# A change to a kernel

A Trainium2 kernel in raw Bass. Each change is traced through the code before it is run; then its result is given, and at the end why.

## The inputs

From the reference program:

~~~python
D_MODEL = 1024
BATCH = 1
SEQ = 4096
DEPTH = 1
DEC_BATCH = 8
DEC_SEQ = 16
PAST_LEN = 1024
CHUNK = 64
SSD_WIDTH = D_MODEL // 2
SSD_HEAD_DIM = 64
SSD_HEADS = SSD_WIDTH // SSD_HEAD_DIM
SSD_GROUPS = 2
SSD_HEADS_PER_GROUP = SSD_HEADS // SSD_GROUPS
SSD_STATE = 128
CONV_WIDTH = 4
CONV_DIM = SSD_WIDTH + 2 * SSD_GROUPS * SSD_STATE
GMLP_WIDTH = D_MODEL - SSD_WIDTH
GMLP_GROUPS = 8
GMLP_GROUP_DIM = GMLP_WIDTH // GMLP_GROUPS
GMLP_CHUNK = 128
IN_PROJ = SSD_WIDTH + CONV_DIM + SSD_HEADS + 2 * GMLP_WIDTH
N_EXPERT_GROUPS = 4
EXPERTS_PER_GROUP = 8
N_EXPERTS = N_EXPERT_GROUPS * EXPERTS_PER_GROUP
TOP_K_IN_GROUP = 2
D_EXPERT = 256
MOE_BLOCK = 128
EPS = 1e-6
kernel_name = "hybrid_ssd_gmlp_hmoe_stream_step"
~~~

The reference program's inputs, by name, type and shape:

~~~text
x_prompt: float32 [1, 4096, 1024]
x_sample: float32 [8, 16, 1024]
cache_conv: float32 [1, 8, 3, 1024]
state_ssm: float32 [1, 8, 8, 64, 128]
norm1_g: float32 [1, 1024]
w_in: float32 [1, 1024, 2568]
conv_w: float32 [1, 4, 1024]
conv_b: float32 [1, 1024]
dt_bias: float32 [1, 8]
a_log: float32 [1, 8]
d_skip: float32 [1, 8]
ssm_norm_g: float32 [1, 512]
ln_v_g: float32 [1, 512]
ln_v_b: float32 [1, 512]
w_spatial: float32 [1, 8, 128, 128]
b_spatial: float32 [1, 8, 128]
w_out: float32 [1, 1024, 1024]
norm2_g: float32 [1, 1024]
w_router_group: float32 [1, 1024, 4]
b_router_group: float32 [1, 4]
w_router_expert: float32 [1, 1024, 32]
b_router_expert: float32 [1, 32]
w_gate: float32 [1, 32, 1024, 256]
w_up: float32 [1, 32, 1024, 256]
w_down: float32 [1, 32, 256, 1024]
final_norm_g: float32 [1024]
~~~

## The kernel

This version passes the check below. Parts that the changes do not touch are left out, as marked.

~~~python
from contextlib import ExitStack
import concourse.bass as bass
from concourse import mybir
F32 = mybir.dt.float32
I32 = mybir.dt.int32
U32 = mybir.dt.uint32
ALU = mybir.AluOpType
ACT = mybir.ActivationFunctionType
AX = mybir.AxisListType
P = 128
D = 1024
KD = D // P
SEQ = 4096
NP = SEQ // P
NT = NP + 1
T = NT * P
SB, SL = 8, 16
H, HD = 8, 64
G, N = 2, 128
W = H * HD
CD = W + 2 * G * N
CB = CD // P
CW = 4
INP = W + CD + H + 2 * W
COL_Z, COL_X, COL_DT, COL_GU, COL_GV = 0, W, W + CD, W + CD + H, W + CD + H + W
NG, EG = 4, 8
NE = NG * EG
DE = 256
NR = NG + NE
R_G1, R_CBIAS, R_CW = 0, KD, KD + CB
R_BSP = R_CW + CW * CB
R_SG = R_BSP + H
R_BSS = R_SG + W // P
NROW = R_BSS + H
N_ROWS = 6
N_CONST = 3 + 2 + 3 + 2 + 1
W_GROUPS = ((COL_X, 512), (COL_X + 512, 512 + H), (COL_GU, 512), (COL_GV, 512), (COL_Z, 512))
NINIT = NE * T // P // 8
NBLK = 2 * T // P + NE
EPS = 1e-6
ARTANH = (2.000000007681758, 0.6666632164140268, 0.40024595229739224, 0.27965157758356346, 0.28157778304302755)
BIG = 1e30
class Steps:
    def __init__(self, eng, sem, fence=lambda n, k: None):
        self.eng, self.sem, self.base, self.n, self.fence = eng, sem, 0, 0, fence
    def inc(self, ins):
        self.n += 1
        ins.then_inc(self.sem, 1)
    def wait(self):
        self.eng.wait_ge(self.sem, self.base + self.n)
        self.fence(self.base, 0)
    def link(self, ins):
        self.inc(ins)
        self.wait()
    def loop_begin(self, per_turn):
        self.before, self.per_turn = self.base + self.n, per_turn
    def loop_at(self, turn):
        self.base, self.n = turn * self.per_turn + self.before, 0
    def loop_end(self, turns):
        assert self.n == self.per_turn, (self.n, self.per_turn)
        self.base, self.n = self.before + turns * self.per_turn, 0
def after(eng, sem, n):
    if isinstance(n, int) and n <= 0:
        return
    eng.wait_ge(sem, n)
DVE_TURN, POOL_TURN = 100, 32
GB = 4
WSLOTS = 4
def build(nc, x_prompt, x_sample, cache_conv, state_ssm, norm1_g, w_in, conv_w, conv_b, dt_bias, a_log,
# ... lines 70 to 73 left out
    with ctx:
        def sb(name, shape, dt=F32):
            return ctx.enter_context(nc.sbuf_tensor(name, shape, dt))
        def ps(name, shape):
            return ctx.enter_context(nc.psum_tensor(name, shape, F32))
        def sem(name):
            return ctx.enter_context(nc.semaphore(name))
        x2_d = nc.dram_tensor("x2_rows", [T + P, D], F32).ap()
        h2_d = nc.dram_tensor("h2_rows", [T + P, D], F32).ap()
        slot_d = nc.dram_tensor("slot_tokens", [NE * T + P, 2], F32).ap()
        W_IN = KD * INP
        ARENA = W_IN + KD * D
        arena = sb("arena", [P, ARENA])
# ... lines 87 to 97 left out
        neg_half = sb("neg_half", [P, 2])
        tok_id = sb("tok_id", [P, 1])
        g2_b = sb("g2_b", [P, D])
        lng_b = sb("lng_b", [P, W])
        lnb_b = sb("lnb_b", [P, W])
# ... lines 103 to 111 left out
        x_res = [sb(f"x_res{u}", [P, D]) for u in range(2)]
        hT = [sb(f"hT{u}", [P, KD, P]) for u in range(2)]
        xbc = sb("xbc", [P, CD])
        xT = sb("xT", [P, CB, P + CW - 1])
# ... lines 116 to 118 left out
        gu = [sb("gu", [P, W])] * 2
# ... lines 120 to 130 left out
        h2 = sb("h2", [P, D])
# ... lines 132 to 142 left out
        sq = sb("sq", [P, 4])
        rs = sb("rs", [P, 8])
# ... lines 145 to 154 left out
        slots_f = slots[:, :].bitcast(F32)
        spare = sb("spare", [P, 4])
# ... lines 157 to 161 left out
        tok_i = sb("tok_i", [P, P], I32)
        wt = sb("wt", [P, P])
        hb2 = [gv[:, 0:DE], gv[:, DE:2 * DE]]
        PB = [ps(f"PB{u}", [P, 512]) for u in range(2)]
        TB = [ps(f"TB{u}", [P, 4, P]) for u in range(2)]
        SS = ps("SS", [P, 2, 512])
        YB = ps("YB", [P, 512])
        MB = ps("MB", [P, 512])
# ... lines 170 to 174 left out
        names = """consts w_scaled eout_a cols_full cols_out ws_full ws_out
# ... lines 176 to 184 left out
            smp_zero smp_cache_T smp_cache_out smp_ws_T smp_ws_out smp_st_T smp_st_out smp_masks smp_dec_full
            smp_dec_out smp_new stateT_full stateT_out
            tab_cols tab_rows rows_ready lists_T lists_out tables gx_T gx_out0 gx_out1 gu_full silu_out hb_ready hbT_full hbT_out
            dn_full dn_out0 dn_out1 fin_sq fin_r fin_out""".split()
        s = {n: sem(n) for n in names}
        x_loaded = [sem(f"x_loaded{u}") for u in range(2)]
        res_loaded = [sem(f"res_loaded{u}") for u in range(2)]
# ... lines 192 to 194 left out
        x2_stored, h2_stored = sem("x2_stored"), sem("h2_stored")
        convp_stored, convs_stored, ssm_stored = (sem(n) for n in ("convp_stored", "convs_stored", "ssm_stored"))
        smp_loaded = sem("smp_loaded")
        w_loaded, wd_loaded = sem("w_loaded"), sem("wd_loaded")
        lists_loaded = sem("lists_loaded")
        gathered = [sem(f"gathered{n}") for n in range(GB)]
        added = sem("added")
        fx_loaded = [sem(f"fx_loaded{r}") for r in range(4)]
        fy_stored = [sem(f"fy_stored{u}") for u in range(2)]
        gf_loaded, pool_fin, slots_set = (sem(n) for n in ("gf_loaded", "pool_fin", "slots_set"))
        dve_step, pool_step = sem("dve_step"), sem("pool_step")
        x_tiles = x_prompt.rearrange("a (t p) d -> (a t) p d", p=P)
        y_tiles = y_prompt.rearrange("a (t p) d -> (a t) p d", p=P)
        x2_tiles = x2_d.rearrange("(t p) d -> t p d", p=P)
        h2_tiles = h2_d.rearrange("(t p) d -> t p d", p=P)
        def at_tile(tiles, t):
            if isinstance(t, int):
                return tiles[t, :, :]
            return tiles[bass.ds(t, 1), :, :].rearrange("a p d -> (a p) d")
        def input_tile(t):
            if isinstance(t, int) and t == NP:
                return x_sample.rearrange("b l d -> (b l) d")
            return at_tile(x_tiles, t)
        used = [0]
        def take(n):
            used[0] += n
            assert used[0] <= ARENA, used[0]
            return arena[:, used[0] - n:used[0]]
        CMW = SB * (P + SL)
# ... lines 224 to 234 left out
        used[0] = 0
        WSLOT = KD * 2 * DE + 2 * D
        SLOT_AT = [(k + WSLOTS - 1) % WSLOTS * WSLOT for k in range(WSLOTS)]
        SLOT = [arena[:, a:a + WSLOT] for a in SLOT_AT]
        assert sample_end <= SLOT_AT[0], sample_end
        FB = 4
        x_row = [take(D) for _ in range(FB)]
        used[0] = WSLOTS * WSLOT
        gf_b = take(D)
        fin_o = [take(D) for _ in range(2)]
        fin_s = take(D)
        def half(b):
            return slice(4 * b, 4 * b + 4)
        def flat(ap):
            return ap.rearrange("p a b -> p (a b)")
        class Turn:
# ... lines 251 to 257 left out
        def over_tiles(eng, turn, steps=None, per_turn=0):
# ... lines 259 to 279 left out
        def block_of(t):
            return lambda c: t[:, c * P:(c + 1) * P]
# ... lines 282 to 404 left out
        def pe_sample_setup(pe):
            pe.wait_ge(smp_loaded, 16 * (SB + 2))
            pe.wait_ge(s["state_ready"], NP + 1)
            R = SB * (CW - 1)
# ... lines 409 to 546 left out
        def act_x2sq(act, i, j, u):
            act.wait_ge(s["x2_half"], 2 * (i + 1))
            after(act, h2_stored, 16 * i)
            after(act, s["h2T_full"], 2 * i)
            nc.scalar.activation(h2[:, :], x_res[u][:, :], ACT.Square, accum_out=sq[:, 1:2]).then_inc(s["x2sq_ready"], 1)
        def act_xsq(act, j, u):
            act.wait_ge(x_loaded[u], 16 * (j + 1))
            nc.scalar.activation(flat(hT[u][:, :, :]), x_in[u][:, :], ACT.Square, accum_out=sq[:, 0:1]).then_inc(s["xsq_ready"], 1)
        def act_xT(act, t, u):
            for b in range(2):
                act.wait_ge(s["xT_full"], 2 * t + 1 + b)
                nc.scalar.activation(hT[u][:, half(b), :], TB[b][:, :, :], ACT.Copy).then_inc(s["xT_out"], 1)
        def act_h2T(act, i):
            for b in range(2):
                act.wait_ge(s["h2T_full"], 2 * i - 1 + b)
                nc.scalar.activation(tT[:, half(b), :], TB[b][:, :, :], ACT.Copy).then_inc(s["h2T_out"], 1)
        def act_sample_setup(act):
            R = SB * (CW - 1)
# ... lines 565 to 580 left out
        def act_phase1(act):
            for u in range(2):
                if u == 1:
                    act.wait_ge(s["xr_ready"], 1)
                act_xsq(act, 0, u)
                act_xT(act, u, u)
            act.wait_ge(s["proj0"], 1)
            nc.scalar.activation(xbc[:, 0:512], PB[0][:, :], ACT.Copy).then_inc(s["xbc0_out"], 1)
            act.wait_ge(s["proj1"], 1)
            nc.scalar.activation(xbc[:, 512:], PB[1][:, :], ACT.Copy).then_inc(s["xbc1_out"], 1)
            act.wait_ge(s["proj_gu"], 1)
            nc.scalar.activation(gu[0][:, :], PB[0][:, :], ACT.Gelu_apprx_tanh).then_inc(s["gu_out"], 1)
            act.wait_ge(s["proj_gv"], 1)
            nc.scalar.activation(gv[:, :], PB[1][:, :], ACT.Gelu_apprx_tanh).then_inc(s["gv_out"], 1)
            act.wait_ge(const_loaded, 16 * N_CONST)
            nc.scalar.activation(aneg_b[:, :], alog_b, ACT.Exp).then_inc(s["eout_a"], 1)
            act.wait_ge(s["dtneg_ready"], 1)
            nc.scalar.activation(dtw[:, 2, :], dtw[:, 1, :], ACT.Exp).then_inc(s["dtexp_ready"], 1)
            act.wait_ge(s["proj_z"], 1)
            nc.scalar.activation(zz[0][:, :], PB[1][:, :], ACT.Copy).then_inc(s["z_out"], 1)
            over_tiles(act, lambda tn: act_turn(act, tn))
        V = nc.vector
        def per_head(ap):
            return ap.rearrange("p (h a) -> p h a", a=1).broadcast_to([P, H, HD])
        def heads(ap):
            return ap.rearrange("p (h d) -> p h d", h=H)
# ... lines 607 to 706 left out
        def over(mask, n):
            return mask[:, :].rearrange("p (a t) -> p a t", a=1).broadcast_to([P, n, P])
        def dve_scale_x(dve, t, u):
            dve.wait_ge(s["xr_ready"], t + 1)
            V.tensor_scalar(x_in[u][:, :], x_in[u][:, :], rs[:, 0:1], None, ALU.mult).then_inc(s["x_scaled"], 1)
# ... lines 712 to 753 left out
        def dve_slots(dve, st, i):
# ... lines 755 to 769 left out
            st.link(V.scalar_tensor_tensor(out=rt[:, 1:2], in0=k2, scalar=float(T), in1=p2, op0=ALU.mult, op1=ALU.add))
            after(dve, scattered, 32 * (i - 1))
            st.inc(V.tensor_scalar(slots[:, 0:2], rt[:, 0:2], float(NE * T), None, ALU.add))
            for k, weight in enumerate((w1, w2)):
                st.inc(V.tensor_copy(slots_f[:, 2 + 2 * k:3 + 2 * k], tok_id[:, :]))
                st.inc(V.tensor_copy(slots_f[:, 3 + 2 * k:4 + 2 * k], weight))
            st.wait()
            V.tensor_scalar(tok_id[:, :], tok_id[:, :], float(P), None, ALU.add).then_inc(s["slots_ready"], 1)
            dve.wait_ge(s["slots_ready"], i)
        def dve_sample_masks(dve, st):
# ... lines 780 to 800 left out
        def dve_phase1(dve):
            st = Steps(dve, dve_step)
            V.memset(xT[:, :, 0:CW - 1], 0.0).then_inc(s["halo_saved"], 1)
            st.inc(V.memset(carry[:, :], 0.0))
            V.memset(state[:, :], 0.0).then_inc(s["state_ready"], 1)
            dve_scale_x(dve, 0, 0)
            dve_scale_x(dve, 1, 1)
            dve.wait_ge(s["cols_full"], 1)
            V.tensor_copy(cols[:, :], MB[:, 0:NROW]).then_inc(s["cols_out"], 1)
            dve.wait_ge(s["consts"], 1)
            st.link(V.tensor_scalar(place_i, place_i, P - 1, None, ALU.bitwise_and))
            V.tensor_scalar(slot_init[:, :, 0], place_i, float(T), None, ALU.add).then_inc(slots_set, 1)
            dve.wait_ge(s["cols_out"], 1)
            for g, (c, n) in enumerate(W_GROUPS):
                dve.wait_ge(win_loaded[g], 16)
                for k in range(KD):
                    ins = V.tensor_scalar(w_in_sb[:, k, c:c + n], w_in_sb[:, k, c:c + n], cols[:, R_G1 + k:R_G1 + k + 1], None, ALU.mult)
                ins.then_inc(s["w_scaled"], 1)
            dve.wait_ge(s["eout_a"], 1)
            st.link(V.tensor_scalar(aneg_b[:, :], aneg_b[:, :], -1.0, None, ALU.mult))
            dve_dt(dve, st, 0)
            dve_v(dve, st, 0)
            dve.wait_ge(s["ws_full"], 1)
            for b in range(2):
                V.tensor_tensor(wsT[:, half(b), :], SS[:, b, :].rearrange("p (h t) -> p h t", h=4), over(tri, 4),
                                ALU.mult).then_inc(s["ws_out"], 1)
            dve.wait_ge(wout_loaded, 16)
            for k in range(W // P):
                ins = V.tensor_scalar(w_out_sb[:, k, :], w_out_sb[:, k, :], cols[:, R_SG + k:R_SG + k + 1], None, ALU.mult)
            ins.then_inc(s["w_scaled"], 1)
            over_tiles(dve, lambda tn: dve_turn(dve, st, tn), st, DVE_TURN)
            return st
        def fence(n, k):
            if not isinstance(n, int):
                nc.gpsimd.tensor_tensor(spare[:, k:k + 1], neg_half[:, 0:1], neg_half[:, 0:1], ALU.mult)
        def root(pool, st, out, in_, scale, n):
            st.link(nc.gpsimd.tensor_scalar(out, in_, scale, EPS, ALU.mult, ALU.add))
            return nc.gpsimd.tensor_tensor(out, out, neg_half[:, 0:n], ALU.pow)
# ... lines 839 to 864 left out
        def pool_v(pool, st, t):
            pool.wait_ge(s["bn_ready"], t + 1)
            fence(t, 1)
            root(pool, st, rs[:, 4:5], mv[:, 1:2], 1.0, 1).then_inc(s["vr_ready"], 1)
# ... lines 869 to 896 left out
        def pool_phase1(pool):
            g = nc.gpsimd
            st = Steps(pool, pool_step, fence)
            def select(out, in_, op, fill, base, pattern, mult):
                st.link(g.affine_select(out=out, in_=in_, compare_op=op, fill=fill, base=base, pattern=pattern,
                                        channel_multiplier=mult))
            st.inc(g.memset(neg_half[:], -0.5))
            st.inc(g.memset(ident[:], 0.0))
            st.inc(g.memset(ones[:], 1.0))
            st.inc(g.memset(row_s[:], 1.0))
            st.link(g.memset(slot_init[:], 0))
            select(ident[:], ident[:], ALU.not_equal, 1.0, 0, [[-1, P]], 1)
            select(tri[:], ones[:], ALU.is_ge, 0.0, 0, [[1, P]], -1)
            select(stri[:], ones[:], ALU.is_gt, 0.0, 0, [[1, P]], -1)
            q_of = blk_s[:].rearrange("p (q l) -> p q l", q=SB)
            select(row_s[:], row_s[:], ALU.is_ge, 0.0, 0, [[-SL, SB]], 1)
            select(row_s[:], row_s[:], ALU.is_ge, 0.0, SL - 1, [[SL, SB]], -1)
            select(q_of, ones[:].rearrange("p (q l) -> p q l", q=SB), ALU.is_ge, 0.0, 0, [[-SL, SB], [0, SL]], 1)
            select(q_of, q_of, ALU.is_ge, 0.0, SL - 1, [[SL, SB], [0, SL]], -1)
            st.link(g.tensor_tensor(tri_s[:], tri[:], blk_s[:], ALU.mult))
            st.inc(g.iota(iota_i[:, 0:NG], pattern=[[1, NG]], base=-NG, channel_multiplier=0))
            st.inc(g.iota(iota_i[:, NG:NR], pattern=[[1, NE]], base=-NE, channel_multiplier=0))
            st.inc(g.iota(place_i, pattern=[[1, NINIT]], base=0, channel_multiplier=NINIT % P))
            st.link(g.iota(iota_i[:, NR:NR + 1], pattern=[[1, 1]], base=0, channel_multiplier=1))
            st.inc(g.tensor_copy(iota_g[:], iota_i[:, 0:NG]))
            st.inc(g.tensor_copy(iota_e[:], iota_i[:, NG:NR]))
            st.inc(g.tensor_copy(tok0[:], iota_i[:, NR:NR + 1]))
            g.tensor_copy(tok_id[:], iota_i[:, NR:NR + 1]).then_inc(s["consts"], 1)
            for t in range(2):
                pool.wait_ge(s["xsq_ready"], t + 1)
                if t == 1:
                    pool.wait_ge(s["x_scaled"], 1)
                root(pool, st, rs[:, 0:1], sq[:, 0:1], 1.0 / D, 1).then_inc(s["xr_ready"], 1)
            pool_dt(pool, st, 0)
            pool_v(pool, st, 0)
            over_tiles(pool, lambda tn: pool_turn(pool, st, tn), st, POOL_TURN)
            return st
        def sp_turn(sp, tn):
# ... lines 935 to 939 left out
            if tn.prev:
                sp.wait_ge(s["h2_ready"], i)
                sp.dma_start(at_tile(x2_tiles, i - 1), x_res[v][:, :]).then_inc(x2_stored, 16)
                sp.dma_start(at_tile(h2_tiles, i - 1), h2[:, :]).then_inc(h2_stored, 16)
            if tn.end:
                sp.dma_start(at_tile(x2_tiles, NT), x_res[v][:, :]).then_inc(x2_stored, 16)
                sp.dma_start(at_tile(h2_tiles, NT), h2[:, :]).then_inc(h2_stored, 16)
            if tn.next:
                after(sp, x2_stored, 16 * i)
                sp.dma_start(x_res[v][:, :], input_tile(i + 1)).then_inc(res_loaded[v], 16)
            if isinstance(i, int) and i == NP - 1:
                sp.wait_ge(s["xbc1_out"], NP)
                sp.dma_start(conv_prompt[0, 0, :, :], xbc[P - CW + 1:, :]).then_inc(convp_stored, 16)
                sp.wait_ge(s["dt_done"], NT)
                sp.dma_start(cache_sb[0:SB * (CW - 1), :], cache_conv.rearrange("a q l c -> (a q l) c")).then_inc(smp_loaded, 16)
# ... lines 955 to 965 left out
        def store_states(sp):
            sp.wait_ge(s["smp_new"], 8)
            sp.dma_start(ssm_sample.rearrange("a q (b h) d n -> (h d) (a q) b n", b=4), st_old).then_inc(ssm_stored, 16)
            sp.wait_ge(s["stateT_out"], 1)
            sp.dma_start(ssm_prompt.rearrange("a q (b h) d n -> (h d) (a q b) n", b=4),
                         tmp[:, :].rearrange("p (b n) -> p b n", b=4)).then_inc(ssm_stored, 16)
# ... lines 972 to 974 left out
            def small(dst, src, loaded=const_loaded):
                sp.dma_start(dst, src).then_inc(loaded, 16)
                count[loaded] += 1
# ... lines 978 to 1009 left out
        TAB_SLOT, TAB_NTH, TAB_EXPERT, TAB_PEND = 0, 1, 2, 3
        hTb = xdt[:, 0:2 * P].rearrange("p (k t) -> p k t", k=2)
        silu_g = [ycat[:, 0:DE], ycat[:, DE:2 * DE]]
        YBv = YB[:, 0:2 * P].rearrange("p (k t) -> p k t", k=2)
        list_rows = h2[:, 0:2 * P]
        g_buf = [x_in[0][:, :], x_in[1][:, :], flat(xc[:, :, :]), flat(dec[:, :, :])]
        y_buf = [x_res[0][:, :], x_res[1][:, :], flat(tT[:, :, :]), flat(wsT[:, :, :])]
        SURE = 2 * T // P // 2
        PAIRS = NBLK // 2
        def entry(eng, row, at, low, high):
            return eng.value_load(tab[0:1, row, at:at + 1], min_val=low, max_val=high)
        def pairs_used(eng):
            return eng.value_load(misc[0:1, 0:1], min_val=SURE, max_val=PAIRS)
        def over_pairs(eng, step):
            used = pairs_used(eng)
            for j in range(PAIRS):
                if j < SURE:
                    step(2 * j)
                    step(2 * j + 1)
                else:
                    with eng.If(j < used):
                        step(2 * j)
                        step(2 * j + 1)
            return used
        def dve_tables(dve, st):
# ... lines 1035 to 1077 left out
            dve.wait_ge(s["tab_rows"], 1)
            V.tensor_copy(tab[0:1, :, :], MB[0:1, :].rearrange("p (a b) -> p a b", a=4)).then_inc(s["tables"], 1)
            dve.wait_ge(s["lists_T"], 1)
            V.tensor_copy(tok_i[:, :], PB[1][:, 0:P]).then_inc(s["lists_out"], 1)
            V.tensor_copy(wt[:, :], PB[1][:, P:2 * P]).then_inc(s["lists_out"], 1)
        def load_row(sp, q, r):
            sp.dma_start(x_row[r], at_tile(x2_tiles, FB * q + r)).then_inc(fx_loaded[r], 16)
        def sp_phase2(sp):
            def of(x, e):
                return x[0, e, :, :] if isinstance(e, int) else x[0, bass.ds(e, 1), :, :].rearrange("a k n -> (a k) n")
            def load_gate_up(e, slot):
                gup = SLOT[slot][:, 0:KD * 2 * DE].rearrange("p (k n) -> p k n", k=KD)
                sp.dma_start(gup[:, :, 0:DE], of(w_gate, e).rearrange("(k p) n -> p k n", p=P)).then_inc(w_loaded, 16)
                sp.dma_start(gup[:, :, DE:], of(w_up, e).rearrange("(k p) n -> p k n", p=P)).then_inc(w_loaded, 16)
            def load_down(e, slot):
                dn = SLOT[slot][:, KD * 2 * DE:].rearrange("p (k n) -> p k n", k=2)
                sp.dma_start(dn, of(w_down, e).rearrange("(k p) n -> p k n", p=P)).then_inc(w_loaded, 16)
            sp.wait_ge(s["x2_half"], 2 * NT)
            load_gate_up(0, 0)
            load_down(0, 0)
            store_states(sp)
            sp.wait_ge(s["tables"], 1)
            sp.wait_ge(ssm_stored, 32)
            experts = sp.value_load(misc[0:1, 1:2], min_val=1, max_val=NE)
            for k in range(1, NE):
                with sp.If(k < experts):
                    expert = entry(sp, TAB_EXPERT, k, 0, NE - 1)
                    sp.wait_ge(w_loaded, 48 * k)
                    if k >= WSLOTS:
                        before = entry(sp, TAB_PEND, k - WSLOTS, 1, NBLK + 1)
                        sp.wait_ge(s["gu_full"], before)
                        load_gate_up(expert, k % WSLOTS)
                        sp.wait_ge(s["dn_full"], before)
                        load_down(expert, k % WSLOTS)
                    else:
                        load_gate_up(expert, k)
                        load_down(expert, k)
            sp.dma_start(gf_b, final_norm_g.rearrange("(a n) -> a n", a=1).broadcast_to([P, D])).then_inc(gf_loaded, 16)
        def pool_phase2(pool):
            pool.wait_ge(s["rows_ready"], 1)
            pool.wait_ge(scattered, 32 * NT)
            pool.wait_ge(h2_stored, 16 * (NT + 1))
            nc.gpsimd.indirect_dma_start(out=list_rows, out_offset=None, in_=slot_d.rearrange("(r n) a -> r (n a)", n=P),
                                         in_offset=bass.IndirectOffsetOnAxis(ap=row_i[:, 0:1], axis=0)).then_inc(lists_loaded, 16)
            pool.wait_ge(s["lists_out"], 2)
            pool.wait_ge(s["tables"], 1)
            def gather(b):
                n = b % GB
                after(pool, s["gx_T"], 2 * (b - GB + 1))
                nc.gpsimd.indirect_dma_start(out=g_buf[n], out_offset=None, in_=h2_d[:, :],
                                             in_offset=bass.IndirectOffsetOnAxis(ap=tok_i[:, b:b + 1], axis=0)).then_inc(gathered[n], 16)
            def step(b):
                gather(b + 3)
                after(pool, added, 16 * b)
                for k in range(2):
                    pool.wait_ge(s[f"dn_out{k}"], b + 1)
                nc.gpsimd.indirect_dma_start(out=x2_d[:, :], in_=y_buf[b % GB], in_offset=None, compute_op=ALU.add,
                                             out_offset=bass.IndirectOffsetOnAxis(ap=tok_i[:, b:b + 1], axis=0)).then_inc(added, 16)
                if b % 2 and b // 2 >= SURE - 1:
                    pool.wait_ge(gathered[(b + 3) % GB], 16 * ((b + 3) // GB + 1))
            for n in range(3):
                gather(n)
            return over_pairs(pool, step)
        def pe_rows(pe, b):
            pe.wait_ge(gathered[b % GB], 16 * (b // GB + 1))
            for k in range(2):
                after(pe, s[f"gx_out{k}"], b)
                for c in range(4):
                    mm = nc.tensor.transpose(TB[k][:, c, :], g_buf[b % GB][:, (4 * k + c) * P:(4 * k + c + 1) * P], ident[:])
                mm.then_inc(s["gx_T"], 1)
        def pe_gate_up(pe, b):
            u = b % 2
            slot = entry(pe, TAB_SLOT, b, 0, SLOT_AT[0])
            pe.wait_ge(w_loaded, entry(pe, TAB_NTH, b, 1, NE) * 48)
            for k in range(2):
                pe.wait_ge(s[f"gx_out{k}"], b + 1)
            after(pe, s["hb_ready"], b - 1)
            for k in range(KD):
                mm = nc.tensor.matmul(PB[u][:, :], hT[u][:, k, :], arena[:, bass.ds(slot + k * 2 * DE, 2 * DE)],
                                      start=k == 0, stop=k == KD - 1)
            mm.then_inc(s["gu_full"], 1)
# ... lines 1159 to 1168 left out
        def pe_phase2(pe):
# ... lines 1170 to 1175 left out
            def step(b):
                u = b % 2
                pe_gate_up(pe, b + 1)
                slot = entry(pe, TAB_SLOT, b, 0, SLOT_AT[0])
                pe.wait_ge(s["hb_ready"], b + 1)
                after(pe, s["hbT_out"], b)
                for k in range(2):
                    mm = nc.tensor.transpose(YBv[:, k, :], hb2[u][:, k * P:(k + 1) * P], ident[:])
                mm.then_inc(s["hbT_full"], 1)
                pe_rows(pe, b + 2)
                pe.wait_ge(s["hbT_out"], b + 1)
                for n in range(2):
                    after(pe, s[f"dn_out{n}"], b)
                    for k in range(2):
                        mm = nc.tensor.matmul(SS[:, n, :], hTb[:, k, :],
                                              arena[:, bass.ds(slot + KD * 2 * DE + k * D + n * 512, 512)],
                                              start=k == 0, stop=k == 1)
                mm.then_inc(s["dn_full"], 1)
            pe_rows(pe, 0)
            pe_rows(pe, 1)
            pe_gate_up(pe, 0)
            over_pairs(pe, step)
        def act_phase2(act):
            act.wait_ge(x2_stored, 16 * (NT + 1))
            act.wait_ge(s["lists_out"], 2)
            act.wait_ge(s["tables"], 1)
            def rows0(b):
                u = b % 2
                act.wait_ge(s["gx_T"], 2 * b + 1)
                after(act, s["gu_full"], b)
                nc.scalar.activation(hT[u][:, half(0), :], TB[0][:, :, :], ACT.Copy).then_inc(s["gx_out0"], 1)
            def silu(b):
                u = b % 2
                act.wait_ge(s["gu_full"], b + 2)
                after(act, s["hb_ready"], b - 1)
                nc.scalar.activation(silu_g[u], PB[u][:, 0:DE], ACT.Silu).then_inc(s["silu_out"], 1)
            def step(b):
                act.wait_ge(s["hbT_full"], b + 1)
                after(act, s["dn_full"], b + 1)
                nc.scalar.activation(hTb, YBv, ACT.Copy).then_inc(s["hbT_out"], 1)
                silu(b + 1)
                rows0(b + 2)
                act.wait_ge(s["dn_full"], b + 2)
                after(act, added, 16 * (b - GB + 1))
                nc.scalar.activation(y_buf[b % GB][:, 0:512], SS[:, 0, :], ACT.Copy, scale=wt[:, b:b + 1]).then_inc(s["dn_out0"], 1)
            rows0(0)
            rows0(1)
            silu(0)
            return over_pairs(act, step)
        def dve_phase2(dve, st):
            def rows1(b):
                u = b % 2
                dve.wait_ge(s["gx_T"], 2 * b + 2)
                after(dve, s["gu_full"], b)
                V.tensor_copy(hT[u][:, half(1), :], TB[1][:, :, :]).then_inc(s["gx_out1"], 1)
            def gate(b):
                u = b % 2
                dve.wait_ge(s["silu_out"], b + 1)
                after(dve, s["hbT_full"], b - 1)
                V.tensor_tensor(hb2[u], silu_g[u], PB[u][:, DE:], ALU.mult).then_inc(s["hb_ready"], 1)
            def step(b):
                gate(b + 1)
                rows1(b + 2)
                dve.wait_ge(s["dn_full"], b + 2)
                after(dve, added, 16 * (b - GB + 1))
                V.tensor_scalar(y_buf[b % GB][:, 512:], SS[:, 1, :], wt[:, b:b + 1], None, ALU.mult).then_inc(s["dn_out1"], 1)
            dve.wait_ge(x2_stored, 16 * (NT + 1))
            dve.wait_ge(convs_stored, 16 * CW)
            dve.wait_ge(s["tables"], 1)
            rows1(0)
            rows1(1)
            gate(0)
            return over_pairs(dve, step)
        LAST = NP // FB
        def over_out(eng, turn):
            for r in range(FB):
                turn(0, r)
            with eng.Fori(1, LAST - 1) as q:
                for r in range(FB):
                    turn(q, r)
            for t in range(NP - FB, NT):
                turn(t // FB, t % FB)
        def whole(eng, used):
            eng.wait_ge(s["gx_T"], 4 * used + 4)
            eng.wait_ge(s["dn_full"], 2 * used + 1)
        def sp_phase3(sp):
            used = pairs_used(sp)
            sp.wait_ge(added, 32 * used)
            whole(sp, used)
            for r in range(FB):
                load_row(sp, 0, r)
            def turn(q, r):
                t = FB * q + r
                sp.wait_ge(s["fin_out"], t + 1)
                known = isinstance(t, int)
                out = y_sample.rearrange("b l d -> (b l) d") if known and t == NP else at_tile(y_tiles, t)
                sp.dma_start(out, fin_o[r % 2]).then_inc(fy_stored[r % 2], 16)
                if not known or t + FB <= NP:
                    load_row(sp, q + 1, r)
            over_out(sp, turn)
            for u in range(2):
                sp.wait_ge(fy_stored[u], 16 * (NP // 2 + 1 - u))
            for sm, n in ((convp_stored, 1), (convs_stored, CW), (ssm_stored, 2), (x2_stored, NT + 1), (h2_stored, NT + 1)):
                sp.wait_ge(sm, 16 * n)
        def pool_phase3(pool, used):
            def turn(q, r):
                t = FB * q + r
                o = r % 2
                pool.wait_ge(s["fin_sq"], t + 1)
                after(pool, s["fin_out"], t - 1)
                fence(t, 2)
                nc.gpsimd.tensor_scalar(rs[:, o:o + 1], sq[:, o:o + 1], 1.0 / D, EPS, ALU.mult, ALU.add).then_inc(pool_fin, 1)
                pool.wait_ge(pool_fin, t + 1)
                nc.gpsimd.tensor_tensor(rs[:, o:o + 1], rs[:, o:o + 1], neg_half[:, 0:1], ALU.pow).then_inc(s["fin_r"], 1)
            fence(used, 3)
            over_out(pool, turn)
        def act_phase3(act, used):
            def turn(q, r):
                t = FB * q + r
                act.wait_ge(fx_loaded[r], 16 * (q + 1))
                after(act, s["fin_r"], t - 1)
                after(act, s["fin_sq"], t)
                nc.scalar.activation(fin_s, x_row[r], ACT.Square, accum_out=sq[:, r % 2:r % 2 + 1]).then_inc(s["fin_sq"], 1)
            over_out(act, turn)
        def dve_phase3(dve, used):
            def turn(q, r):
                t = FB * q + r
                o = r % 2
                dve.wait_ge(fx_loaded[r], 16 * (q + 1))
                dve.wait_ge(s["fin_r"], t + 1)
                after(dve, fy_stored[o], 16 * (2 * q + r // 2))
                V.scalar_tensor_tensor(out=fin_o[o], in0=x_row[r], scalar=rs[:, o:o + 1], in1=gf_b,
                                       op0=ALU.mult, op1=ALU.mult).then_inc(s["fin_out"], 1)
            dve.wait_ge(gf_loaded, 16)
            over_out(dve, turn)
        block = ctx.enter_context(nc.Block())
        @block.tensor
        def _(pe):
            pe_phase1(pe)
            pe_phase2(pe)
        @block.scalar
        def _(act):
            act_phase1(act)
            act_phase3(act, act_phase2(act))
        @block.vector
        def _(dve):
            st = dve_phase1(dve)
            dve_tables(dve, st)
            dve_phase3(dve, dve_phase2(dve, st))
        @block.gpsimd
        def _(pool):
            st = pool_phase1(pool)
            pool_phase3(pool, pool_phase2(pool))
        @block.sync
        def _(sp):
            sp_phase1(sp)
            sp_phase2(sp)
            sp_phase3(sp)
_INS = ["x_prompt", "x_sample", "cache_conv", "state_ssm", "norm1_g", "w_in", "conv_w", "conv_b", "dt_bias", "a_log",
        "d_skip", "ssm_norm_g", "ln_v_g", "ln_v_b", "w_spatial", "b_spatial", "w_out", "norm2_g",
        "w_router_group", "b_router_group", "w_router_expert", "b_router_expert", "w_gate", "w_up", "w_down",
        "final_norm_g"]
_OUTS = [(1, SEQ, D), (SB, SL, D), (1, 1, CW - 1, CD), (1, 1, H, HD, N), (1, SB, CW - 1, CD), (1, SB, H, HD, N),
         (1, SB, SL, W)]
def kernel(**inputs):
# ... lines 1341 to 1345 left out
    for name in _INS:
        a = _np.ascontiguousarray(inputs[name])
        arrays[f"in_{name}"] = a
        args.append(nc.dram_tensor(f"in_{name}", a.shape, mybir.dt.from_np(a.dtype), kind="ExternalInput").ap())
    for i, shape in enumerate(_OUTS):
        args.append(nc.dram_tensor(f"out_{i}", shape, F32, kind="ExternalOutput").ap())
# ... lines 1352 to 1355 left out
~~~

## The check

Each version is built for the chip and then run in the instruction-level simulator with its race detector on. The run must end, and the outputs must be finite and agree with the reference within bounds. A version can fail by a data race, a semaphore race, a deadlock, NaN or inf, wrong values, a read of memory that it has not written, or a refusal by the build. The simulator fills memory that was never written with NaN and refuses most reads of bytes that still belong to an earlier tile.

## Change 1, to the kernel above

~~~diff
--- before.py
+++ after.py
@@ -63,7 +63,8 @@
     if isinstance(n, int) and n <= 0:
         return
     eng.wait_ge(sem, n)
-DVE_TURN, POOL_TURN = 100, 32
+LATER = 8192
+DVE_TURN, POOL_TURN = 104, 32
 GB = 4
 WSLOTS = 4
 def build(nc, x_prompt, x_sample, cache_conv, state_ssm, norm1_g, w_in, conv_w, conv_b, dt_bias, a_log,
@@ -78,8 +79,9 @@
             return ctx.enter_context(nc.psum_tensor(name, shape, F32))
         def sem(name):
             return ctx.enter_context(nc.semaphore(name))
-        x2_d = nc.dram_tensor("x2_rows", [T + P, D], F32).ap()
+        x2_d = nc.dram_tensor("x2_rows", [T, D], F32).ap()
         h2_d = nc.dram_tensor("h2_rows", [T + P, D], F32).ap()
+        first_d = nc.dram_tensor("first_rows", [T, D], F32).ap()
         slot_d = nc.dram_tensor("slot_tokens", [NE * T + P, 2], F32).ap()
         W_IN = KD * INP
         ARENA = W_IN + KD * D
@@ -185,7 +187,7 @@
             smp_zero smp_cache_T smp_cache_out smp_ws_T smp_ws_out smp_st_T smp_st_out smp_masks smp_dec_full
             smp_dec_out smp_new stateT_full stateT_out
             tab_cols tab_rows rows_ready lists_T lists_out tables gx_T gx_out0 gx_out1 gu_full silu_out hb_ready hbT_full hbT_out
-            dn_full dn_out0 dn_out1 fin_sq fin_r fin_out""".split()
+            dn_full dn_out0 dn_out1 idx_out x2_added first_added fin_mean fin_sq fin_r fin_out all_stored""".split()
         s = {n: sem(n) for n in names}
         x_loaded = [sem(f"x_loaded{u}") for u in range(2)]
         res_loaded = [sem(f"res_loaded{u}") for u in range(2)]
@@ -198,15 +200,15 @@
         w_loaded, wd_loaded = sem("w_loaded"), sem("wd_loaded")
         lists_loaded = sem("lists_loaded")
         gathered = [sem(f"gathered{n}") for n in range(GB)]
-        added = sem("added")
-        fx_loaded = [sem(f"fx_loaded{r}") for r in range(4)]
-        fy_stored = [sem(f"fy_stored{u}") for u in range(2)]
-        gf_loaded, pool_fin, slots_set = (sem(n) for n in ("gf_loaded", "pool_fin", "slots_set"))
+        first_set, first_kept = sem("first_set"), sem("first_kept")
+        first_back, x2_back, y_stored = ([sem(f"{n}{u}") for u in range(2)] for n in ("first_back", "x2_back", "y_stored"))
+        gf_loaded, slots_set = (sem(n) for n in ("gf_loaded", "slots_set"))
         dve_step, pool_step = sem("dve_step"), sem("pool_step")
         x_tiles = x_prompt.rearrange("a (t p) d -> (a t) p d", p=P)
         y_tiles = y_prompt.rearrange("a (t p) d -> (a t) p d", p=P)
         x2_tiles = x2_d.rearrange("(t p) d -> t p d", p=P)
         h2_tiles = h2_d.rearrange("(t p) d -> t p d", p=P)
+        first_tiles = first_d.rearrange("(t p) d -> t p d", p=P)
         def at_tile(tiles, t):
             if isinstance(t, int):
                 return tiles[t, :, :]
@@ -216,6 +218,8 @@
                 return x_sample.rearrange("b l d -> (b l) d")
             return at_tile(x_tiles, t)
         used = [0]
+        def flat_of(ap):
+            return ap.rearrange("p a b -> p (a b)")
         def take(n):
             used[0] += n
             assert used[0] <= ARENA, used[0]
@@ -237,12 +241,11 @@
         SLOT_AT = [(k + WSLOTS - 1) % WSLOTS * WSLOT for k in range(WSLOTS)]
         SLOT = [arena[:, a:a + WSLOT] for a in SLOT_AT]
         assert sample_end <= SLOT_AT[0], sample_end
-        FB = 4
-        x_row = [take(D) for _ in range(FB)]
         used[0] = WSLOTS * WSLOT
         gf_b = take(D)
-        fin_o = [take(D) for _ in range(2)]
-        fin_s = take(D)
+        f_buf = [take(D) for _ in range(2)]
+        m_buf = [take(D), xbc[:, :]]
+        xr_buf = [flat_of(xT[:, :, :])[:, 0:D], g2_b[:, :]]
         def half(b):
             return slice(4 * b, 4 * b + 4)
         def flat(ap):
@@ -770,9 +773,12 @@
             st.link(V.scalar_tensor_tensor(out=rt[:, 1:2], in0=k2, scalar=float(T), in1=p2, op0=ALU.mult, op1=ALU.add))
             after(dve, scattered, 32 * (i - 1))
             st.inc(V.tensor_scalar(slots[:, 0:2], rt[:, 0:2], float(NE * T), None, ALU.add))
-            for k, weight in enumerate((w1, w2)):
-                st.inc(V.tensor_copy(slots_f[:, 2 + 2 * k:3 + 2 * k], tok_id[:, :]))
+            for k, (mine, other, weight) in enumerate(((k1, k2, w1), (k2, k1, w2))):
+                st.inc(V.tensor_scalar(slots_f[:, 2 + 2 * k:3 + 2 * k], mine, other, float(LATER), ALU.is_gt, ALU.mult))
                 st.inc(V.tensor_copy(slots_f[:, 3 + 2 * k:4 + 2 * k], weight))
+            st.wait()
+            for k in range(2):
+                st.inc(V.tensor_tensor(slots_f[:, 2 + 2 * k:3 + 2 * k], slots_f[:, 2 + 2 * k:3 + 2 * k], tok_id[:, :], ALU.add))
             st.wait()
             V.tensor_scalar(tok_id[:, :], tok_id[:, :], float(P), None, ALU.add).then_inc(s["slots_ready"], 1)
             dve.wait_ge(s["slots_ready"], i)
@@ -941,8 +947,8 @@
                 sp.wait_ge(s["h2_ready"], i)
                 sp.dma_start(at_tile(x2_tiles, i - 1), x_res[v][:, :]).then_inc(x2_stored, 16)
                 sp.dma_start(at_tile(h2_tiles, i - 1), h2[:, :]).then_inc(h2_stored, 16)
+                sp.dma_start(at_tile(first_tiles, i - 1), g2_b[:, :]).then_inc(first_set, 16)
             if tn.end:
-                sp.dma_start(at_tile(x2_tiles, NT), x_res[v][:, :]).then_inc(x2_stored, 16)
                 sp.dma_start(at_tile(h2_tiles, NT), h2[:, :]).then_inc(h2_stored, 16)
             if tn.next:
                 after(sp, x2_stored, 16 * i)
@@ -1011,9 +1017,10 @@
         hTb = xdt[:, 0:2 * P].rearrange("p (k t) -> p k t", k=2)
         silu_g = [ycat[:, 0:DE], ycat[:, DE:2 * DE]]
         YBv = YB[:, 0:2 * P].rearrange("p (k t) -> p k t", k=2)
-        list_rows = h2[:, 0:2 * P]
+        list_rows = gu[0][:, 0:2 * P]
         g_buf = [x_in[0][:, :], x_in[1][:, :], flat(xc[:, :, :]), flat(dec[:, :, :])]
         y_buf = [x_res[0][:, :], x_res[1][:, :], flat(tT[:, :, :]), flat(wsT[:, :, :])]
+        first_i, last_i, smp_i = (lng_b[:, k * P:(k + 1) * P].bitcast(I32) for k in range(3))
         SURE = 2 * T // P // 2
         PAIRS = NBLK // 2
         def entry(eng, row, at, low, high):
@@ -1078,10 +1085,17 @@
             dve.wait_ge(s["tab_rows"], 1)
             V.tensor_copy(tab[0:1, :, :], MB[0:1, :].rearrange("p (a b) -> p a b", a=4)).then_inc(s["tables"], 1)
             dve.wait_ge(s["lists_T"], 1)
-            V.tensor_copy(tok_i[:, :], PB[1][:, 0:P]).then_inc(s["lists_out"], 1)
+            st.link(V.tensor_copy(first_i, PB[1][:, 0:P]))
+            V.tensor_scalar(tok_i[:, :], first_i, LATER - 1, None, ALU.bitwise_and).then_inc(s["lists_out"], 1)
             V.tensor_copy(wt[:, :], PB[1][:, P:2 * P]).then_inc(s["lists_out"], 1)
-        def load_row(sp, q, r):
-            sp.dma_start(x_row[r], at_tile(x2_tiles, FB * q + r)).then_inc(fx_loaded[r], 16)
+            early, last_f = lnb_b[:, 0:P], lnb_b[:, P:2 * P]
+            st.link(V.tensor_copy(last_f, first_i))
+            st.link(V.tensor_scalar(early, last_f, float(LATER), 2.0 * LATER, ALU.is_lt, ALU.mult))
+            st.link(V.scalar_tensor_tensor(out=last_f, in0=last_f, scalar=float(-LATER), in1=early, op0=ALU.add, op1=ALU.add))
+            st.inc(V.tensor_copy(last_i, last_f))
+            st.link(V.tensor_scalar(early, last_f, float(SEQ), 2.0 * LATER, ALU.is_lt, ALU.mult))
+            st.link(V.scalar_tensor_tensor(out=last_f, in0=last_f, scalar=float(-SEQ), in1=early, op0=ALU.add, op1=ALU.add))
+            V.tensor_copy(smp_i, last_f).then_inc(s["idx_out"], 1)
         def sp_phase2(sp):
             def of(x, e):
                 return x[0, e, :, :] if isinstance(e, int) else x[0, bass.ds(e, 1), :, :].rearrange("a k n -> (a k) n")
@@ -1093,6 +1107,7 @@
                 dn = SLOT[slot][:, KD * 2 * DE:].rearrange("p (k n) -> p k n", k=2)
                 sp.dma_start(dn, of(w_down, e).rearrange("(k p) n -> p k n", p=P)).then_inc(w_loaded, 16)
             sp.wait_ge(s["x2_half"], 2 * NT)
+            sp.dma_start(gf_b, final_norm_g.rearrange("(a n) -> a n", a=1).broadcast_to([P, D])).then_inc(gf_loaded, 16)
             load_gate_up(0, 0)
             load_down(0, 0)
             store_states(sp)
@@ -1112,32 +1127,61 @@
                     else:
                         load_gate_up(expert, k)
                         load_down(expert, k)
-            sp.dma_start(gf_b, final_norm_g.rearrange("(a n) -> a n", a=1).broadcast_to([P, D])).then_inc(gf_loaded, 16)
         def pool_phase2(pool):
             pool.wait_ge(s["rows_ready"], 1)
             pool.wait_ge(scattered, 32 * NT)
-            pool.wait_ge(h2_stored, 16 * (NT + 1))
             nc.gpsimd.indirect_dma_start(out=list_rows, out_offset=None, in_=slot_d.rearrange("(r n) a -> r (n a)", n=P),
                                          in_offset=bass.IndirectOffsetOnAxis(ap=row_i[:, 0:1], axis=0)).then_inc(lists_loaded, 16)
             pool.wait_ge(s["lists_out"], 2)
             pool.wait_ge(s["tables"], 1)
+            pool.wait_ge(h2_stored, 16 * (NT + 1))
+            def rows_of(dram, out, index, b, done, last=T - 1):
+                nc.gpsimd.indirect_dma_start(out=out, out_offset=None, in_=dram, bounds_check=last, oob_is_err=False,
+                                             in_offset=bass.IndirectOffsetOnAxis(ap=index[:, b:b + 1], axis=0)).then_inc(done, 16)
+            def rows_to(dram, src, index, b, done, last=T - 1):
+                nc.gpsimd.indirect_dma_start(out=dram, in_=src, in_offset=None, bounds_check=last, oob_is_err=False,
+                                             out_offset=bass.IndirectOffsetOnAxis(ap=index[:, b:b + 1], axis=0)).then_inc(done, 16)
             def gather(b):
                 n = b % GB
                 after(pool, s["gx_T"], 2 * (b - GB + 1))
-                nc.gpsimd.indirect_dma_start(out=g_buf[n], out_offset=None, in_=h2_d[:, :],
-                                             in_offset=bass.IndirectOffsetOnAxis(ap=tok_i[:, b:b + 1], axis=0)).then_inc(gathered[n], 16)
+                rows_of(h2_d[:, :], g_buf[n], tok_i, b, gathered[n], T + P - 1)
+            def residual(b):
+                after(pool, s["x2_added"], b - 1)
+                rows_of(x2_d[:, :], xr_buf[b % 2], last_i, b, x2_back[b % 2])
+            def earlier(b):
+                after(pool, first_kept, 16 * b)
+                after(pool, s["fin_sq"], b - 1)
+                rows_of(first_d[:, :], m_buf[b % 2], last_i, b, first_back[b % 2])
             def step(b):
-                gather(b + 3)
-                after(pool, added, 16 * b)
                 for k in range(2):
                     pool.wait_ge(s[f"dn_out{k}"], b + 1)
-                nc.gpsimd.indirect_dma_start(out=x2_d[:, :], in_=y_buf[b % GB], in_offset=None, compute_op=ALU.add,
-                                             out_offset=bass.IndirectOffsetOnAxis(ap=tok_i[:, b:b + 1], axis=0)).then_inc(added, 16)
+                rows_to(first_d[:, :], y_buf[b % GB], first_i, b, first_kept)
+                gather(b + 3)
+                residual(b + 1)
+                pool.wait_ge(s["fin_sq"], b + 1)
+                r = rs[:, b % 2:b % 2 + 1]
+                nc.gpsimd.tensor_scalar(r, sq[:, b % 2:b % 2 + 1], 1.0 / D, EPS, ALU.mult, ALU.add).then_inc(s["fin_mean"], 1)
+                pool.wait_ge(s["fin_mean"], b + 1)
+                nc.gpsimd.tensor_tensor(r, r, neg_half[:, 0:1], ALU.pow).then_inc(s["fin_r"], 1)
+                earlier(b + 1)
+                pool.wait_ge(s["fin_out"], b + 1)
+                rows_to(y_prompt.rearrange("a n d -> (a n) d"), f_buf[b % 2], last_i, b, y_stored[b % 2], SEQ - 1)
+                rows_to(y_sample.rearrange("a n d -> (a n) d"), f_buf[b % 2], smp_i, b, y_stored[b % 2], P - 1)
                 if b % 2 and b // 2 >= SURE - 1:
                     pool.wait_ge(gathered[(b + 3) % GB], 16 * ((b + 3) // GB + 1))
+                    pool.wait_ge(x2_back[0], 16 * ((b + 1) // 2 + 1))
+                    pool.wait_ge(first_back[0], 16 * ((b + 1) // 2))
             for n in range(3):
                 gather(n)
-            return over_pairs(pool, step)
+            pool.wait_ge(s["idx_out"], 1)
+            pool.wait_ge(x2_stored, 16 * NT)
+            pool.wait_ge(convs_stored, 16 * CW)
+            pool.wait_ge(first_set, 16 * NT)
+            residual(0)
+            used = over_pairs(pool, step)
+            for u in range(2):
+                pool.wait_ge(y_stored[u], 32 * used)
+            nc.gpsimd.tensor_tensor(spare[:, 3:4], neg_half[:, 0:1], neg_half[:, 0:1], ALU.mult).then_inc(s["all_stored"], 1)
         def pe_rows(pe, b):
             pe.wait_ge(gathered[b % GB], 16 * (b // GB + 1))
             for k in range(2):
@@ -1196,7 +1240,7 @@
             pe_gate_up(pe, 0)
             over_pairs(pe, step)
         def act_phase2(act):
-            act.wait_ge(x2_stored, 16 * (NT + 1))
+            act.wait_ge(x2_stored, 16 * NT)
             act.wait_ge(s["lists_out"], 2)
             act.wait_ge(s["tables"], 1)
             def rows0(b):
@@ -1216,12 +1260,15 @@
                 silu(b + 1)
                 rows0(b + 2)
                 act.wait_ge(s["dn_full"], b + 2)
-                after(act, added, 16 * (b - GB + 1))
+                after(act, first_kept, 16 * (b - GB + 1))
+                after(act, s["x2_added"], b - GB + 1)
                 nc.scalar.activation(y_buf[b % GB][:, 0:512], SS[:, 0, :], ACT.Copy, scale=wt[:, b:b + 1]).then_inc(s["dn_out0"], 1)
+                act.wait_ge(s["first_added"], b + 1)
+                nc.scalar.activation(m_buf[b % 2], f_buf[b % 2], ACT.Square, accum_out=sq[:, b % 2:b % 2 + 1]).then_inc(s["fin_sq"], 1)
             rows0(0)
             rows0(1)
             silu(0)
-            return over_pairs(act, step)
+            over_pairs(act, step)
         def dve_phase2(dve, st):
             def rows1(b):
                 u = b % 2
@@ -1237,77 +1284,32 @@
                 gate(b + 1)
                 rows1(b + 2)
                 dve.wait_ge(s["dn_full"], b + 2)
-                after(dve, added, 16 * (b - GB + 1))
+                after(dve, first_kept, 16 * (b - GB + 1))
                 V.tensor_scalar(y_buf[b % GB][:, 512:], SS[:, 1, :], wt[:, b:b + 1], None, ALU.mult).then_inc(s["dn_out1"], 1)
-            dve.wait_ge(x2_stored, 16 * (NT + 1))
+                f = f_buf[b % 2]
+                for k in range(2):
+                    dve.wait_ge(s[f"dn_out{k}"], b + 1)
+                dve.wait_ge(x2_back[b % 2], 16 * (b // 2 + 1))
+                after(dve, y_stored[b % 2], 32 * (b // 2))
+                V.tensor_tensor(f, y_buf[b % GB], xr_buf[b % 2], ALU.add).then_inc(s["x2_added"], 1)
+                dve.wait_ge(s["x2_added"], b + 1)
+                after(dve, first_back[b % 2], 16 * ((b + 1) // 2))
+                V.tensor_tensor(f, f, m_buf[b % 2], ALU.add).then_inc(s["first_added"], 1)
+                dve.wait_ge(s["fin_r"], b + 1)
+                V.scalar_tensor_tensor(out=f, in0=f, scalar=rs[:, b % 2:b % 2 + 1], in1=gf_b, op0=ALU.mult,
+                                       op1=ALU.mult).then_inc(s["fin_out"], 1)
+            dve.wait_ge(x2_stored, 16 * NT)
             dve.wait_ge(convs_stored, 16 * CW)
             dve.wait_ge(s["tables"], 1)
             rows1(0)
             rows1(1)
             gate(0)
-            return over_pairs(dve, step)
-        LAST = NP // FB
-        def over_out(eng, turn):
-            for r in range(FB):
-                turn(0, r)
-            with eng.Fori(1, LAST - 1) as q:
-                for r in range(FB):
-                    turn(q, r)
-            for t in range(NP - FB, NT):
-                turn(t // FB, t % FB)
-        def whole(eng, used):
-            eng.wait_ge(s["gx_T"], 4 * used + 4)
-            eng.wait_ge(s["dn_full"], 2 * used + 1)
-        def sp_phase3(sp):
-            used = pairs_used(sp)
-            sp.wait_ge(added, 32 * used)
-            whole(sp, used)
-            for r in range(FB):
-                load_row(sp, 0, r)
-            def turn(q, r):
-                t = FB * q + r
-                sp.wait_ge(s["fin_out"], t + 1)
-                known = isinstance(t, int)
-                out = y_sample.rearrange("b l d -> (b l) d") if known and t == NP else at_tile(y_tiles, t)
-                sp.dma_start(out, fin_o[r % 2]).then_inc(fy_stored[r % 2], 16)
-                if not known or t + FB <= NP:
-                    load_row(sp, q + 1, r)
-            over_out(sp, turn)
-            for u in range(2):
-                sp.wait_ge(fy_stored[u], 16 * (NP // 2 + 1 - u))
-            for sm, n in ((convp_stored, 1), (convs_stored, CW), (ssm_stored, 2), (x2_stored, NT + 1), (h2_stored, NT + 1)):
+            dve.wait_ge(gf_loaded, 16)
+            over_pairs(dve, step)
+        def sp_end(sp):
+            sp.wait_ge(s["all_stored"], 1)
+            for sm, n in ((convp_stored, 1), (convs_stored, CW), (ssm_stored, 2), (x2_stored, NT), (h2_stored, NT + 1)):
                 sp.wait_ge(sm, 16 * n)
-        def pool_phase3(pool, used):
-            def turn(q, r):
-                t = FB * q + r
-                o = r % 2
-                pool.wait_ge(s["fin_sq"], t + 1)
-                after(pool, s["fin_out"], t - 1)
-                fence(t, 2)
-                nc.gpsimd.tensor_scalar(rs[:, o:o + 1], sq[:, o:o + 1], 1.0 / D, EPS, ALU.mult, ALU.add).then_inc(pool_fin, 1)
-                pool.wait_ge(pool_fin, t + 1)
-                nc.gpsimd.tensor_tensor(rs[:, o:o + 1], rs[:, o:o + 1], neg_half[:, 0:1], ALU.pow).then_inc(s["fin_r"], 1)
-            fence(used, 3)
-            over_out(pool, turn)
-        def act_phase3(act, used):
-            def turn(q, r):
-                t = FB * q + r
-                act.wait_ge(fx_loaded[r], 16 * (q + 1))
-                after(act, s["fin_r"], t - 1)
-                after(act, s["fin_sq"], t)
-                nc.scalar.activation(fin_s, x_row[r], ACT.Square, accum_out=sq[:, r % 2:r % 2 + 1]).then_inc(s["fin_sq"], 1)
-            over_out(act, turn)
-        def dve_phase3(dve, used):
-            def turn(q, r):
-                t = FB * q + r
-                o = r % 2
-                dve.wait_ge(fx_loaded[r], 16 * (q + 1))
-                dve.wait_ge(s["fin_r"], t + 1)
-                after(dve, fy_stored[o], 16 * (2 * q + r // 2))
-                V.scalar_tensor_tensor(out=fin_o[o], in0=x_row[r], scalar=rs[:, o:o + 1], in1=gf_b,
-                                       op0=ALU.mult, op1=ALU.mult).then_inc(s["fin_out"], 1)
-            dve.wait_ge(gf_loaded, 16)
-            over_out(dve, turn)
         block = ctx.enter_context(nc.Block())
         @block.tensor
         def _(pe):
@@ -1316,21 +1318,21 @@
         @block.scalar
         def _(act):
             act_phase1(act)
-            act_phase3(act, act_phase2(act))
+            act_phase2(act)
         @block.vector
         def _(dve):
             st = dve_phase1(dve)
             dve_tables(dve, st)
-            dve_phase3(dve, dve_phase2(dve, st))
+            dve_phase2(dve, st)
         @block.gpsimd
         def _(pool):
-            st = pool_phase1(pool)
-            pool_phase3(pool, pool_phase2(pool))
+            pool_phase1(pool)
+            pool_phase2(pool)
         @block.sync
         def _(sp):
             sp_phase1(sp)
             sp_phase2(sp)
-            sp_phase3(sp)
+            sp_end(sp)
 _INS = ["x_prompt", "x_sample", "cache_conv", "state_ssm", "norm1_g", "w_in", "conv_w", "conv_b", "dt_bias", "a_log",
         "d_skip", "ssm_norm_g", "ln_v_g", "ln_v_b", "w_spatial", "b_spatial", "w_out", "norm2_g",
         "w_router_group", "b_router_group", "w_router_expert", "b_router_expert", "w_gate", "w_up", "w_down",
~~~

### Trace

1. The diff, in order.
- `LATER = 8192`; `DVE_TURN` 100 → 104.
- `x2_d` shrinks to T rows; `first_d` [T, D] is new.
- Semaphores: `idx_out`, `x2_added`, `first_added`, `fin_mean`, `all_stored`, `first_set`, `first_kept`, `first_back`, `x2_back`, `y_stored` in; `added`, `fx_loaded`, `fy_stored`, `pool_fin` out.
- Arena tail: `f_buf` ×2, `m_buf[0]`. `m_buf[1]` = `xbc`; `xr_buf` = `xT` and `g2_b`.
- `dve_slots` adds 8192 to a token in its higher expert's list.
- `sp_turn` stores `g2_b` into `first_d`; the h2/x2 tail changes.
- `list_rows` moves to `gu`; index tables go in `lng_b`, scratch in `lnb_b`.
- `gf_b` loads earlier. Phase 2 takes over the residual, norm and store; phase 3 goes.

2. Does the Steps count still agree? `dve_slots` had 4 incs in its loop. It now has 4 plus 2 adds, so +2 per tile. The constant grows by 4, which fits a loop body of two tiles (the buffers alternate by u). `over_tiles` is left out, so the body's length is not printed. `Steps.loop_end` would assert otherwise.

3. Arena space: ARENA = 20544 + 8192 = 28736. The tail starts at 4·6144 = 24576; `gf_b`, two `f_buf` and one `m_buf` take 4096, giving 28672. It fits. This was `w_out` memory. SP loads `gf_b` only after `x2_half` reaches 2·NT, the same wait that protects slot 0.

4. Indices. A first token (<4224): `first_i` = token; `last` = token − 8192 + 16384 ≥ 8192, out of bounds. A later token: `first_i` ≥ 8192 is out of bounds for `first_d`; `last` = token. Padding 4224..4351 exceeds T−1 = 4223 as a first and becomes ≥12416 as a last. `smp_i` is 0..127 only for tokens 4096..4223. `tok_i` = `first_i & 8191` stays below T + P. All values are exact in fp32.

5. Scatter conflict in `slots_f`: `after(dve, scattered, 32 * (i - 1))` precedes the writes, and `st.wait()` stands before the in-place adds and again before `slots_ready`. Closed.

6. Gather counts. `residual(0)`, `residual(2)` raise `x2_back[0]` to 16, 32. DVE waits 16·(b//2+1): 16 at b=0, 16 on the odd semaphore at b=1, 32 at b=2. `earlier(1)` gives `first_back[1]` 16, `earlier(2)` gives `first_back[0]` 16. DVE waits 0, 16, 16, 32 at b=0,1,2,3. At b = 2·SURE−1 = 65 the Pool tail waits `x2_back[0]` ≥ 16·34 and `first_back[0]` ≥ 16·33; both match issued counts.

7. Can two DMAs on one semaphore confuse a wait? `y_stored[u]` receives two DMAs per block and is waited at 32·(b//2), a full total, before `fin_out` lets the next pair go. `first_kept` is waited at 16·(b+1) in `earlier(b+1)` before the next scatter. The Trainium skill's DMA page says only the full count means landed; each wait takes the full count.

8. Deadlock? Pool step b needs `dn_out` b+1, then `fin_sq`, then `fin_out`. ACT step b gives `dn_out0`, waits `first_added`, gives `fin_sq`. DVE step b gives `dn_out1`, waits `x2_back` (issued in step b−1), gives both additions, waits `fin_r`. PE step b+1 needs `gathered` for b+3, issued in Pool step b once `dn_out` is met. No wait in step b names a product of a later step.

9. Reuse. `y_buf`: ACT waits `first_kept` and `x2_added` for b−4; DVE's own add is four blocks back and waited. `rs`: Pool writes at b after `fin_out` of b−1. `sq`: ACT at b follows `first_added` b+1, which in DVE order follows `fin_r` of b−1. `f_buf`: `fin_r` implies ACT has read it. `xr_buf`: `residual(b+1)` waits `x2_added` b, so block b−1's read is over.

10. DRAM: `earlier(b+1)` may still read `first_d` when `rows_to` of b+1 writes. The rows are disjoint: a token sits once in its lower expert's block and once in its higher one. Row-level accesses do not overlap. Later rows were written by blocks at most b, covered by `first_kept`, provided experts run in ascending order; the table lines are left out.

11. Rows out of bounds: what do the gathers leave? `bounds_check=last, oob_is_err=False` skips them, so `xr_buf` and `m_buf` keep old bytes. Is anything unwritten? `xT`, `g2_b`, `xbc` and the `w_out` area were all written in phase 1. At b=0 `m_buf[0]` is stale `w_out`, which is harmless for output since block 0 has no later tokens.

12. Do the stale bytes stay finite? ACT executes `activation(m_buf[b % 2], f_buf[b % 2], ACT.Square, ...)`, so `m_buf` becomes f². Two blocks on, a skipped row is not refilled, and DVE runs `V.tensor_tensor(f, f, m_buf[b % 2], ALU.add)`. Per skipped row the recurrence is m ← (y + xr + m)². Nothing resets it but a real later token in that partition.

13. By hand, with y + xr + m peaking near 4 among 1024 columns: m = 16, then about 400, 1.6e5, 2.6e10, 6e20, then above 3.4e38, inf, on the sixth or seventh same-parity block.

14. Are such runs met? There are 8448 assignments over 32 experts, about 264 each, hence about three blocks, the third mostly padding. Top 2 is within a group of eight, so its first expert has no later rows and the second about one in seven. Experts 0 to 4 of a group make about 15 blocks, seven or eight of one parity; a partition stays skipped through all with a chance near 0.86·0.71·0.57·0.43 ≈ 0.15. Among 128 partitions several do. Padding at a group's end can lengthen the runs.

15. Consequence: the square and its accumulator are inf. Pool forms inf, and `pow` −0.5 gives 0. DVE then computes inf·0 in `fin_out`, a NaN in `f`. Does it reach an output? `last_i` and `smp_i` are out of bounds for those rows, so the stores skip them; `f` is rebuilt from `y_buf` and `xr_buf`, and `m_buf` is replaced on a real later row. Output rows stay right; inf and NaN exist only on the way.

16. Remaining places. `g2_b` is overwritten by `residual(1)` only after `first_set` ≥ 16·NT. `lng_b` and `lnb_b` are DVE-written tables; `idx_out` guards Pool reads, while `first_i` is linked before `lists_out`. `gu` as list buffer: its late readers are in left-out lines. The end waits `y_stored[u]` ≥ 32·used, matching two DMAs per block of each parity.

17. Forecast: ordering and counts close. The flaw the printed lines establish is repeated squaring in skipped rows of `m_buf`, reaching inf and then NaN in intermediate instructions. If only outputs were tested it would pass. With non-finite values on the way counted, it fails by inf or NaN.

Verdict before the run: it produces NaN or inf (chance of passing: 42 in 100).

### Result

The version produced NaN or inf.

~~~text
NonfiniteError: dt.float32@arena_set+25600:[[28736, 128], [1, 1024]]_acted has 1 nonfinite elements, 0.000762939453125%
~~~

## Trying a fix

Steps 12 and 13 found it. Arena offset 25600 is `f_buf[0]`, 1024 columns wide; one inf among 128·1024 elements is the 0.000762939453125%. The square needs a destination no gather preserves: `h2`, free once `h2_stored` is full. `m_buf` then keeps only finite old bytes.

~~~diff
--- before.py
+++ after.py
@@ -1265,5 +1265,5 @@
                 nc.scalar.activation(y_buf[b % GB][:, 0:512], SS[:, 0, :], ACT.Copy, scale=wt[:, b:b + 1]).then_inc(s["dn_out0"], 1)
                 act.wait_ge(s["first_added"], b + 1)
-                nc.scalar.activation(m_buf[b % 2], f_buf[b % 2], ACT.Square, accum_out=sq[:, b % 2:b % 2 + 1]).then_inc(s["fin_sq"], 1)
+                nc.scalar.activation(h2[:, :], f_buf[b % 2], ACT.Square, accum_out=sq[:, b % 2:b % 2 + 1]).then_inc(s["fin_sq"], 1)
             rows0(0)
             rows0(1)
~~~

No result enters `m_buf` any more, so skipped rows add a bounded value. `h2` is ordered: Pool waits for `h2_stored` 16·(NT + 1) before the gathers that feed ACT, and each square follows the last through `fin_sq`, `fin_r` and `first_added`. No count or space total changes. The risks are a left-out view of `h2` still in use, and a fault in the later blocks or the tail that the inf hid. Chance of passing: 84 in 100.

The patched version passed the check.

The pass confirms that moving the Square's output ends the growth, and that `h2` raised no race in the simulator; nothing was run on a chip. The patch cures the fault and gives up nothing of the change. Skipped rows still add old bytes, now bounded. "one inf" reads more than the message says: it counts a nonfinite element, which may be the square of a finite `f`. That `h2` has no other late reader rested on left-out lines.

## Why change 1 failed

The rule is in the code: with `bounds_check=last, oob_is_err=False`, a skipped gather row keeps what was last written there, so a buffer filled this way must not also take a result that its reader feeds back and that can grow, unless something resets the skipped rows in between. Before the change the Square went to `fin_s`, which no printed line reads, and plain loads filled every row of `x_row`.

By the code, outputs would stay right: the same `last_i`, and `smp_i` derived from it, put the skipped rows outside both stores, and a real later row refills `m_buf`. That rests on the chip skipping such rows; it was not run on a chip.

The trace in hindsight. The forecast was right. Step 12 decided it, with the recurrence on skipped rows of `m_buf`; step 13 carried it past fp32's range. Step 15 is false in part, and the forecast does not rest on it. It puts inf·0 in the turn where the square first overflows; there `f` is still finite, so `fin_out` would give 0, and inf·0 would come only two blocks later, when the inf left in `m_buf` is added into `f`. The run stopped before showing either. Step 14's run lengths assumed evenly spread routing, a guess; the single non-finite element settles that a long enough run occurs on these inputs. Steps 2, 10 and 16 leaned on left-out lines (`over_tiles`, the expert order, readers of `gu`); the patched version, differing in one line, raises no objection to them.

To carry over. Where a gather skips out-of-bounds rows into a reused buffer, check what else writes that buffer between gathers: a scratch result dumped there feeds back through the skipped rows, and a repeated square of values above 1 can grow past fp32 in a few turns.
